# Transformer block with two feed-forward layers and differential and dilated attention

A Trainium2 kernel in Tile, and a series of changes to it. Each change is traced through the code, then its result is given.

The 512 tokens live in `xs` as four tiles of 128, token index 4p + j, and each is normed, transposed on TensorE and split into a high and a low F32R part in `xth` and `xtl`. Most matmuls run as three terms through `mm3`, accumulating in PSUM, where tags `p` and `s` own four banks each. `ffn` streams weights through pool `wp`, keeps the gated hidden layer in a pool named after its tag plus `h`, and adds the normed result back into `xs`. `mixers` projects, runs the dilated attention and then the differential attention as software pipelines, gates both results and projects them out. Semaphores and slot waits are derived from the tile accesses; `behind` only adds issue-order edges on one engine.

## The inputs

The reference program's inputs, by name, type and shape:

~~~text
x: float32 [1, 512, 1024]
positions: int32 [1, 512]
w_in: float32 [1, 1024, 7424]
lambda_q1: float32 [1, 64]
lambda_k1: float32 [1, 64]
lambda_q2: float32 [1, 64]
lambda_k2: float32 [1, 64]
g_subln: float32 [1, 128]
w_proj_a: float32 [1, 1024, 1024]
w_proj_b: float32 [1, 256, 1024]
w_out: float32 [1, 1024, 1024]
w_gu1: float32 [1, 1024, 5632]
w_down1: float32 [1, 2816, 1024]
w_gu2: float32 [1, 1024, 5632]
w_down2: float32 [1, 2816, 1024]
g_pre_ffn1: float32 [1, 1024]
g_post_ffn1: float32 [1, 1024]
g_pre_mix: float32 [1, 1024]
g_post_mix: float32 [1, 1024]
g_pre_ffn2: float32 [1, 1024]
g_post_ffn2: float32 [1, 1024]
~~~

## The kernel

This version passes the check below.

~~~python
import math
from contextlib import ExitStack, contextmanager
import numpy as np
import concourse.bass as bass
import concourse.tile as tile
from concourse import mybir
from concourse.masks import make_identity
from concourse._compat import with_exitstack
F32 = mybir.dt.float32
F32R = mybir.dt.float32r
I32 = mybir.dt.int32
AF = mybir.ActivationFunctionType
ALU = mybir.AluOpType
AX = mybir.AxisListType
P = 128
S = 512
NT = S // P
D = 1024
ND = D // P
FF = 2816
NF = FF // P
EPS = 1e-6
ROPE_THETA = 500000.0
ROT = 16
LAMBDA_INIT = 0.8 - 0.6 * math.exp(-0.3 * 0)
WARM = 9
SCALE = 1.0 / math.sqrt(64)
NEG = -1e30
C_QA, C_KA, C_VA, C_QD, C_KD, C_VD, C_GA, C_GB = 0, 1024, 2048, 3072, 3840, 4608, 5376, 6400
@with_exitstack
def kernel_body(
    ctx: ExitStack,
    tc: tile.TileContext,
    x, positions, w_in, lambda_q1, lambda_k1, lambda_q2, lambda_k2, g_subln,
    w_proj_a, w_proj_b, w_out, w_gu1, w_down1, w_gu2, w_down2,
    g_pre_ffn1, g_post_ffn1, g_pre_mix, g_post_mix, g_pre_ffn2, g_post_ffn2,
    inv_freq, dil_mask,
    out,
):
    nc = tc.nc
    x_v = x.rearrange("b (p j) d -> p j (b d)", j=NT)
    out_v = out.rearrange("b (p j) d -> p j (b d)", j=NT)
    w_in = w_in[0]
    w_gu1, w_gu2 = w_gu1[0], w_gu2[0]
    w_down1, w_down2 = w_down1[0], w_down2[0]
    w_proj_a, w_proj_b, w_out = w_proj_a[0], w_proj_b[0], w_out[0]
    cp = ctx.enter_context(tc.tile_pool(name="cp", bufs=1))
    wp = ctx.enter_context(tc.tile_pool(name="wp", bufs=4))
    sp = ctx.enter_context(tc.tile_pool(name="sp", bufs=4))
    mn = ctx.enter_context(tc.tile_pool(name="mn", bufs=1))
    ps = ctx.enter_context(tc.tile_pool(name="ps", bufs=4, space=bass.MemoryType.PSUM))
    cp.tile([P, 16], F32, name="fill0")
    ident = cp.tile([P, P], F32, name="ident")
    make_identity(nc, ident)
    xs = cp.tile([P, NT, D], F32, name="xs")
    xth = cp.tile([P, ND, S], F32R, name="xth")
    xtl = cp.tile([P, ND, S], F32R, name="xtl")
    def psum1(name):
        return ps.tile([P, 512], F32, tag="p", name=name, bufs=4)
    def psum2(name):
        return [ps.tile([P, 512], F32, tag="s", name=f"{name}_{i}", bufs=4) for i in range(2)]
    def split(hi, lo, src, eng=None):
        nc.scalar.copy(hi, src)
        (eng or nc.vector).tensor_tensor(out=lo, in0=src, in1=hi.bitcast(F32), op=ALU.subtract)
    def mm3(o, ah, al, bh, bl, first, last):
        nc.tensor.matmul(o, ah, bh, start=first, stop=False)
        nc.tensor.matmul(o, ah, bl, start=False, stop=False)
        nc.tensor.matmul(o, al, bh, start=False, stop=last)
    def wload(src, a, b, name):
        raw = wp.tile([P, a, b], F32, tag="wr", name=f"{name}_r", bufs=3)
        nc.sync.dma_start(raw[:], src.rearrange("(k p) c -> p k c", p=P))
        return raw
    def wsplit(raw, a, b, name, eng=None, pool=None):
        hi = (pool or wp).tile([P, a, b], F32R, tag="wh", name=f"{name}_h")
        lo = (pool or wp).tile([P, a, b], F32R, tag="wl", name=f"{name}_l")
        split(hi[:], lo[:], raw[:], eng)
        return hi, lo
    def wunit(src, a, b, name, eng=None, pool=None):
        return wsplit(wload(src, a, b, name), a, b, name, eng, pool)
    def gain(g, tag, on_chip=False):
        t = cp.tile([P, D], F32, tag=tag, name=tag)
        if on_chip:
            nc.scalar.dma_start(t[0:1, :], g)
            ones = sp.tile([P, 512], F32, tag="t", name="ones", bufs=6)
            nc.vector.memset(ones[0:1, :P], 1.0)
            for h in range(2):
                c = slice(h * 512, (h + 1) * 512)
                b = psum1(f"gb{h}")
                nc.tensor.matmul(b[:], ones[0:1, :P], t[0:1, c], start=True, stop=True)
                if h == 0:
                    nc.scalar.copy(t[:, c], b[:])
                else:
                    nc.vector.tensor_copy(t[:, c], b[:])
        else:
            nc.sync.dma_start(t[:], g.broadcast_to([P, D]))
        return t
    def latest(engine):
        return next(i for i in reversed(nc.cur_bb.bb.instructions) if i.engine == engine)
    @contextmanager
    def behind(*ins):
        with ExitStack() as st:
            for i in ins:
                st.enter_context(tc.issue_after(i))
            yield
    def elementwise():
        return latest(mybir.EngineType.DVE), latest(mybir.EngineType.Activation)
    def small(n, name, dt=F32):
        return mn.tile([P, n], dt, tag=f"{name}{n}", name=name, bufs=1 if name[:2] in ("ys", "pi", "pf", "ld", "ta", "bi", "ro", "gs", "nl") else 2 if n == 1 or name in ("orl", "os", "bv", "bi", "br") else 3)
    def newton(eng, v, r, n):
        t = small(n, "nt")
        eng.tensor_tensor(out=t[:], in0=r, in1=r, op=ALU.mult)
        eng.tensor_tensor(out=t[:], in0=t[:], in1=v, op=ALU.mult)
        eng.tensor_scalar(t[:], t[:], -0.5, 1.5, op0=ALU.mult, op1=ALU.add)
        r2 = small(n, "nr")
        eng.tensor_tensor(out=r2[:], in0=r, in1=t[:], op=ALU.mult)
        return r2
    class Rstd:
        def __init__(self, factor, name):
            f2 = 1.0 / (factor * factor)
            self.a, self.b = f2 / D, EPS * f2
            self.ss, self.v = small(2, name), small(1, name + "v")
        def half(self, h, src, table=False):
            nc.scalar.activation(junk[:], src, AF.Square, accum_out=self.ss[:, h:h + 1])
            if h == 0:
                nc.vector.tensor_scalar(self.v[:], self.ss[:, 0:1], self.a, self.b, op0=ALU.mult, op1=ALU.add)
                if table:
                    t = small(1, "tab")
                    nc.scalar.activation(t[:], self.v[:], AF.Sqrt)
        def get(self):
            r = small(1, "rr")
            nc.scalar.activation(r[:], self.ss[:, 1:2], AF.Sqrt, bias=self.v[:, 0:1], scale=self.a)
            v = small(1, "rv")
            nc.vector.tensor_scalar(v[:], self.ss[:, 1:2], self.a, self.v[:, 0:1], op0=ALU.mult, op1=ALU.add)
            nc.vector.reciprocal(r[:], r[:])
            t = small(1, "nt")
            nc.vector.scalar_tensor_tensor(
                out=t[:], in0=r[:], scalar=v[:, 0:1], in1=r[:], op0=ALU.mult, op1=ALU.mult)
            nc.vector.tensor_scalar(t[:], t[:], -0.5, 1.5, op0=ALU.mult, op1=ALU.add)
            r2 = small(1, "nr")
            nc.vector.tensor_tensor(out=r2[:], in0=r[:], in1=t[:], op=ALU.mult)
            return r2
    def rstd_bits(ss, n, width, factor):
        v = small(n, "bv")
        f2 = 1.0 / (factor * factor)
        nc.vector.tensor_scalar(v[:], ss, f2 / width, EPS * f2, op0=ALU.mult, op1=ALU.add)
        i = small(n, "bi", I32)
        nc.vector.tensor_scalar(i[:], v[:].bitcast(I32), 1, None, op0=ALU.logical_shift_right)
        r = small(n, "br", I32)
        nc.vector.tensor_scalar(r[:], i[:], -1.0, float(0x5F3759DF), op0=ALU.mult, op1=ALU.add)
        r = r[:].bitcast(F32)
        for _ in range(3):
            r = newton(nc.gpsimd, v[:], r, n)[:]
        return r
    junk = cp.tile([P, 512], mybir.dt.bfloat16, name="junk")
    def square_sum(acc, src, w):
        nc.scalar.activation(junk[:, :w], src, AF.Square, accum_out=acc)
    norms = [None] * NT
    def pre_norm(j, gb):
        rs = Rstd(1.0, "ss")
        for h in range(2):
            rs.half(h, xs[:, j, h * 512:(h + 1) * 512])
        r = rs.get()
        pts = psum2("xtp")
        for h in range(2):
            cs = slice(h * 512, (h + 1) * 512)
            xn = sp.tile([P, 512], F32, tag="xn", name="xn", bufs=2)
            nc.vector.scalar_tensor_tensor(
                out=xn[:], in0=xs[:, j, cs], scalar=r[:, 0:1], in1=gb[:, cs], op0=ALU.mult, op1=ALU.mult)
            norms[j] = elementwise()
            pt = pts[h]
            for k in range(4):
                nc.tensor.transpose(pt[:, k * P:(k + 1) * P], xn[:, k * P:(k + 1) * P], ident[:])
            o = (slice(None), slice(h * 4, h * 4 + 4), slice(j * P, (j + 1) * P))
            split(xth[o], xtl[o], pt[:].rearrange("p (k c) -> p k c", k=4))
    class Post:
        def __init__(self, g, factor):
            self.g, self.factor = g, factor
            self.yg = [None] * NT
            self.ss = [None] * NT
        def half(self, j, h, y, table=False):
            if h == 0:
                self.yg[j] = [None, None]
                self.ss[j] = Rstd(self.factor, f"ys{j}")
            yg = sp.tile([P, 512], F32, tag="t", name=f"yg{j}{h}", bufs=6)
            self.yg[j][h] = yg
            nc.vector.tensor_tensor(out=yg[:], in0=y, in1=self.g[:, h * 512:(h + 1) * 512], op=ALU.mult)
            self.ss[j].half(h, y, table)
        def finish(self, j, store=False):
            r = self.ss[j].get()
            for h in range(2):
                xh = xs[:, j, h * 512:(h + 1) * 512]
                nc.vector.scalar_tensor_tensor(
                    out=xh, in0=self.yg[j][h][:], scalar=r[:, 0:1], in1=xh, op0=ALU.mult, op1=ALU.add)
                if store:
                    nc.sync.dma_start(out_v[:, j, h * 512:(h + 1) * 512], xh)
    def natural_out(a, w, nk, tag, post, after):
        ys = [t[:] for i in range(2) for t in psum2(f"{tag}y{i}")]
        for u in range(nk // 2):
            wh, wl = wunit(w[u * 256:(u + 1) * 256, 0:512], 2, 512, f"{tag}0_{u}")
            for f in range(2):
                k = 2 * u + f
                for j in range(NT):
                    c = slice(j * P, (j + 1) * P)
                    mm3(ys[j], a(k)[0][:, c], a(k)[1][:, c], wh[:, f, :], wl[:, f, :], k == 0, k == nk - 1)
        for j in range(NT):
            post.half(j, 0, ys[j], table=j == NT - 1)
        zs = [psum1(f"{tag}z{j}")[:] for j in range(NT)]
        nu = nk // 2
        for u in range(nu - 4):
            wh, wl = wunit(w[u * 256:(u + 1) * 256, 512:1024], 2, 512, f"{tag}1_{u}")
            for f in range(2):
                k = 2 * u + f
                for j in range(NT):
                    c = slice(j * P, (j + 1) * P)
                    mm3(zs[j], a(k)[0][:, c], a(k)[1][:, c], wh[:, f, :], wl[:, f, :], k == 0, False)
        us = [wunit(w[u * 256:(u + 1) * 256, 512:1024], 2, 512, f"{tag}1_{u}") for u in range(nu - 4, nu)]
        for j in range(NT):
            c = slice(j * P, (j + 1) * P)
            for i, (wh, wl) in enumerate(us):
                for f in range(2):
                    k = 2 * (nu - 4 + i) + f
                    mm3(zs[j], a(k)[0][:, c], a(k)[1][:, c], wh[:, f, :], wl[:, f, :], k == 0, k == nk - 1)
            with behind(*(norms[j - 2] if after and j == NT - 1 else ())):
                post.half(j, 1, zs[j])
            post.finish(j, store=after is None)
            if after:
                after(j)
    def ffn_units(w_gu, tag, fp):
        def block(m, kh):
            c0 = m * FF + fp * 256
            name = f"{tag}g{fp}_{m}{kh}"
            return (lambda: wload(w_gu[kh * 512:(kh + 1) * 512, c0:c0 + 256], 4, 256, name),
                    lambda raw: wsplit(raw, 4, 256, name))
        return [block(m, kh) for m in range(2) for kh in range(2)]
    def ffn(w_gu, w_down, tag, post, after, first=None, aside=None):
        with tc.tile_pool(name=f"{tag}h", bufs=1, reuse_waits="tile") as hp:
            hth = hp.tile([P, NF, S], F32R, name="hth")
            htl = hp.tile([P, NF, S], F32R, name="htl")
            for fp in range(NF // 2):
                units = first if fp == 0 and first else [sp_(ld()) for ld, sp_ in ffn_units(w_gu, tag, fp)]
                acc = [psum1(f"{tag}a{fp}_{i}") for i in range(4)]
                for cols in ([slice(0, 256), slice(256, 512)] if fp == 0 else [slice(0, 512)]):
                    for m in range(2):
                        for kh in range(2):
                            wh, wl = units[m * 2 + kh]
                            for f in range(2):
                                for k4 in range(4):
                                    k = kh * 4 + k4
                                    c = slice(f * P, (f + 1) * P)
                                    mm3(acc[m * 2 + f][:, cols], wh[:, k4, c], wl[:, k4, c],
                                        xth[:, k, cols], xtl[:, k, cols], k == 0, k == ND - 1)
                for f in range(2):
                    sg = sp.tile([P, S], F32, tag="t", name="sg", bufs=6)
                    nc.scalar.activation(sg[:], acc[f][:], AF.Silu)
                    nc.vector.tensor_tensor(out=sg[:], in0=sg[:], in1=acc[2 + f][:], op=ALU.mult)
                    split(hth[:, fp * 2 + f, :], htl[:, fp * 2 + f, :], sg[:])
                if fp == 2 and aside:
                    aside()
            natural_out(lambda k: (hth[:, k, :], htl[:, k, :]), w_down, NF, tag + "d", post, after)
    def small_tables():
        rope, gsub, nlam = small(NT * 16, "rope"), small(1, "gsub"), small(1, "nlam")
        n = NT * 8
        scratch = sp.tile([P, 512], F32, tag="t", name="rt", bufs=6)
        def piece(i):
            return scratch[:, i * n:(i + 1) * n]
        pi = small(NT, "pi", I32)
        nc.sync.dma_start(pi[:], positions.rearrange("b (p j) -> p (b j)", j=NT))
        fr = piece(0)
        nc.sync.dma_start(fr, inv_freq)
        ab = sp.tile([P, 512], F32, tag="t", name="lq", bufs=6)
        for i, v in enumerate((lambda_q1, lambda_k1, lambda_q2, lambda_k2)):
            nc.sync.dma_start(ab[:, i * 64:(i + 1) * 64], v.broadcast_to([P, 64]))
        nc.sync.dma_start(gsub[:], g_subln.rearrange("a e -> e a"))
        pf = small(NT, "pf")
        nc.vector.tensor_copy(pf[:], pi[:])
        ang = piece(1)
        nc.vector.tensor_tensor(
            out=ang.rearrange("p (j f) -> p j f", j=NT), in0=fr.rearrange("p (j f) -> p j f", j=NT),
            in1=pf[:].unsqueeze(2).broadcast_to([P, NT, 8]), op=ALU.mult)
        a1 = piece(8)
        a2 = piece(2)
        split(a1.bitcast(F32R), a2, ang)
        parts, rest = [], 1.0 / (2.0 * math.pi)
        for _ in range(4):
            e = math.floor(math.log2(rest)) - 11
            b = math.floor(rest / 2.0 ** e) * 2.0 ** e
            parts.append(b)
            rest -= b
        magic = 1.5 * 2.0 ** 23
        def less_round(dst, src):
            t = piece(3)
            nc.vector.tensor_scalar(t, src, magic, None, op0=ALU.add)
            nc.vector.scalar_tensor_tensor(
                out=dst, in0=t, scalar=magic, in1=src, op0=ALU.subtract, op1=ALU.subtract)
        u = piece(4)
        nc.vector.memset(u, 0.0)
        for a, m in ((a2, 3), (a1, 4)):
            for b in reversed(parts[:m]):
                w = piece(5)
                nc.vector.tensor_scalar(w, a, b, None, op0=ALU.mult)
                less_round(w, w)
                nc.vector.tensor_tensor(out=u, in0=u, in1=w, op=ALU.subtract)
        for i, shift in enumerate((0.0, 0.25)):
            v = piece(6 if shift else 7)
            nc.vector.tensor_scalar(v, u, shift, None, op0=ALU.add)
            less_round(v, v)
            nc.scalar.activation(rope[:, i * n:(i + 1) * n], v, AF.Sin, scale=-6.2831850)
        e = []
        for i in range(2):
            a, b = ab[:, i * 128:i * 128 + 64], ab[:, i * 128 + 64:i * 128 + 128]
            nc.vector.tensor_mul(a, a, b)
            d = small(1, f"ld{i}")
            nc.vector.reduce_sum(d[:], a, axis=AX.X)
            nc.scalar.activation(d[:], d[:], AF.Exp)
            e.append(d)
        nc.vector.tensor_tensor(out=nlam[:], in0=e[1][:], in1=e[0][:], op=ALU.subtract)
        nc.vector.tensor_scalar(nlam[:], nlam[:], -LAMBDA_INIT, None, op0=ALU.add)
        return rope, gsub, nlam
    def mixers(mix, rope, gsub, nlam):
        seam = latest(mybir.EngineType.DVE)
        mp = mix.enter_context(tc.tile_pool(name="mp", bufs=1, reuse_waits="tile"))
        odh = mp.tile([P, 2, S], F32R, name="odh")
        odl = mp.tile([P, 2, S], F32R, name="odl")
        cosT = mp.tile([P, S], F32, name="cosT")
        sinT = mp.tile([P, S], F32, name="sinT")
        def tmp(name, dt=F32):
            return sp.tile([P, 512], dt, tag="t", name=name, bufs=6)
        def vproj(c0, cols, put, tag):
            nu = 8 * cols // 1024
            kk = ND // nu
            us = []
            accs = {}
            def token_half(j, h):
                if not us:
                    for u in range(nu):
                        with behind(*(norms[1] if u > 1 and tag == "vd0" else ())):
                            us.append(wunit(w_in[u * kk * P:(u + 1) * kk * P, c0:c0 + cols], kk, cols, f"{tag}{u}"))
                if h == 0:
                    accs[j] = psum1(f"{tag}a{j}")
                acc = accs[j]
                for u in range(h * nu // 2, (h + 1) * nu // 2):
                    wh, wl = us[u]
                    for i in range(kk):
                        k = u * kk + i
                        c = slice(j * P, (j + 1) * P)
                        mm3(acc[:, :cols], xth[:, k, c], xtl[:, k, c], wh[:, i, :], wl[:, i, :], k == 0, k == ND - 1)
                if h == 1:
                    nc.scalar.copy(put(j), acc[:, :cols])
            return [lambda j=j, h=h: token_half(j, h) for j in range(NT) for h in range(2)]
        def rope_tables(seam):
            for n, (dst, shift) in enumerate(((sinT, 0.0), (cosT, 0.25))):
                wide = tmp("wide")
                with behind(seam):
                    nc.vector.memset(wide[:], shift * 4.0)
                wv = wide[:].rearrange("p (j c d) -> p j c d", j=NT, c=2)
                tv = rope[:, n * NT * 8:(n + 1) * NT * 8].rearrange("p (j f) -> p j f", j=NT)
                for c in range(2):
                    if shift == 0.0:
                        nc.vector.tensor_scalar(wv[:, :, c, 0:8], tv, -1.0, None, op0=ALU.mult)
                    else:
                        nc.vector.tensor_copy(wv[:, :, c, 0:8], tv)
                    nc.vector.tensor_copy(wv[:, :, c, 8:16], tv)
                tp = psum1("rtp")
                for j in range(NT):
                    nc.tensor.transpose(tp[:, j * P:(j + 1) * P], wide[:, j * P:(j + 1) * P], ident[:])
                nc.scalar.copy(dst[:], tp[:])
        swap = list(range(8, 16)) + list(range(8)) + list(range(16, 32))
        def qkproj(c0, tag, dst=None, finish=None):
            wh, wl = wunit(w_in[:, c0:c0 + P], ND, P, tag, None if tag[2:] == "0" else nc.gpsimd)
            acc = psum1(f"{tag}a")
            def part(k0):
                for k in range(k0, k0 + 4):
                    mm3(acc[:], wh[:, k, :], wl[:, k, :], xth[:, k, :], xtl[:, k, :], k == 0, k == ND - 1)
                if k0 == 0:
                    return
                zc = dst or tmp("zc")
                sw = tmp("sw")
                nc.vector.stream_shuffle(sw[:], acc[:], swap)
                nc.vector.tensor_tensor(out=zc[:], in0=acc[:], in1=cosT[:], op=ALU.mult)
                nc.gpsimd.tensor_tensor(out=sw[:], in0=sw[:], in1=sinT[:], op=ALU.mult)
                nc.gpsimd.tensor_tensor(out=zc[:], in0=zc[:], in1=sw[:], op=ALU.add)
                if finish:
                    finish(zc)
            return [lambda: part(0), lambda: part(4)]
        half_rows = (slice(0, 64), slice(64, 128))
        def split_q(z, qh, ql, scale):
            nc.scalar.activation(qh, z, AF.Copy, scale=scale)
            nc.vector.scalar_tensor_tensor(
                out=ql, in0=z, scalar=scale, in1=qh.bitcast(F32), op0=ALU.mult, op1=ALU.subtract)
        def paired_scores(os, t, c):
            terms = (("qh", "kh"), ("qh", "kl"), ("ql", "kh"))
            for n, (q, k) in enumerate(terms):
                for i, r in enumerate(half_rows):
                    nc.tensor.matmul(os[i], t[q][r, c], t[k][r, :], start=n == 0, stop=n == len(terms) - 1)
        def pipeline(items, lag, fill, done=None):
            n_all = len(items)
            for n in range(n_all + lag):
                if n < n_all:
                    items[n][0]()
                if n >= lag:
                    items[n - lag][1]()
                for f in fill(n):
                    f()
                if n >= lag:
                    items[n - lag][2]()
                    if done:
                        done(n - lag)
        def gate_steps(cp_, alloc):
            us, acc, sg = {}, {}, {}
            def step(n, cb, f, u):
                if (n, u) not in us:
                    us[n, u] = wunit(w_in[u * 512:(u + 1) * 512, cb + cp_ * 256:cb + cp_ * 256 + 256], 4, 256, f"g{n}{cp_}{u}",
                                     None if cp_ else nc.gpsimd)
                wh, wl = us[n, u]
                if u == 0:
                    acc[n, f] = psum1(f"g{n}{cp_}{f}")
                for i in range(4):
                    k = u * 4 + i
                    c = slice(f * P, (f + 1) * P)
                    mm3(acc[n, f][:], wh[:, i, c], wl[:, i, c], xth[:, k, :], xtl[:, k, :], k == 0, k == ND - 1)
                if u == 1:
                    sg[n, f] = alloc(f"sg{n}{f}")
                    nc.scalar.activation(sg[n, f][:], acc[n, f][:], AF.Sigmoid)
            return [lambda n=n, cb=cb, f=f, u=u: step(n, cb, f, u)
                    for n, cb in (("a", C_GA), ("b", C_GB)) for f in range(2) for u in range(2)], sg
        vp = mix.enter_context(tc.tile_pool(name="vp", bufs=2, reuse_waits="tile"))
        with tc.tile_pool(name="bp", bufs=1, reuse_waits="tile") as bp:
            vd = bp.tile([P, NT, 768], F32, name="vd")
            for f in vproj(C_VD, 512, lambda j: vd[:, j, 0:512], "vd0"):
                f()
            for f in vproj(C_VD + 512, 256, lambda j: vd[:, j, 512:768], "vd1"):
                f()
            mask = bp.tile([P, 9 * P], F32, name="mask")
            nc.sync.dma_start(mask[:], dil_mask)
            rope_tables(seam)
            odn = bp.tile([P, NT, 256], F32, name="odn")
            def pair_proj(sp_):
                steps, t = [], {}
                for g in (1, 2, 0):
                    for n, c in (("q", C_QD), ("k", C_KD)):
                        c0 = c + (2 * g + sp_) * P
                        nm = f"d{n}{sp_}{g}"
                        def make(g=g, n=n, c0=c0, nm=nm):
                            if g == 0:
                                h, l = (bp.tile([P, S], F32R, tag=n + p, name=p + nm, bufs=1) for p in "hl")
                                t[n + "h"], t[n + "l"] = h, l
                                t[n, g, "s"] = qkproj(c0, nm, finish=lambda z: split(h[:], l[:], z[:]))
                            else:
                                z = bp.tile([P, S], F32, tag="zf", name=nm, bufs=6)
                                t[n, g] = z
                                t[n, g, "s"] = qkproj(c0, nm, dst=z)
                            t[n, g, "s"][0]()
                        steps.append(make)
                        steps.append(lambda g=g, n=n: t[n, g, "s"][1]())
                return steps, t
            def pair_attention(sp_, t):
                st = {}
                def products(j):
                    c = slice(j * P, (j + 1) * P)
                    st["sc"] = sc = [psum2(f"dsc{i}") for i in range(2)]
                    paired_scores([sc[i][0][:] for i in range(2)], t, c)
                    for g in (1, 2):
                        for i in range(2):
                            r = half_rows[i]
                            nc.tensor.matmul(sc[i][1][:, (g - 1) * P:g * P], t["q", g][r, c], t["k", g][r, c],
                                             start=True, stop=True)
                def scores(j, i):
                    if i == 0:
                        products(j)
                    sc = st["sc"][i]
                    e = bp.tile([P, 768], F32, tag="e", name="de", bufs=3)
                    m2 = small(2, "dm")
                    for n, (lo, hi, m0) in enumerate(((0, 512, (3 - j) * P), (512, 768, 7 * P))):
                        nc.vector.tensor_tensor_reduce(
                            out=e[:, lo:hi], in0=sc[n][:, :hi - lo], in1=mask[:, m0:m0 + hi - lo], scale=1.0, scalar=NEG,
                            op0=ALU.add, op1=ALU.max, accum_out=m2[:, n:n + 1])
                    nm = small(1, "dn")
                    nc.vector.tensor_scalar(nm[:], m2[:, 0:1], m2[:, 1:2], -SCALE, op0=ALU.max, op1=ALU.mult)
                    l = small(1, "dl")
                    nc.scalar.activation(e[:], e[:], AF.Exp, bias=nm[:, 0:1], scale=SCALE, accum_out=l[:])
                    rl = small(1, "dr")
                    nc.vector.reciprocal(rl[:], l[:])
                    st[j, i] = (e, rl)
                def turn(j, i):
                    e, rl = st[j, i]
                    et = bp.tile([P, 768], F32, tag="et", name="det", bufs=2)
                    for lo, hi in ((0, 4), (4, 6)):
                        tp = psum1("dtp")
                        for b in range(lo, hi):
                            nc.tensor.transpose(tp[:, (b - lo) * P:(b - lo + 1) * P], e[:, b * P:(b + 1) * P], ident[:])
                        nc.scalar.copy(et[:, lo * P:hi * P], tp[:, :(hi - lo) * P])
                    st[j, i] = (et, rl)
                def values(j, i):
                    s_ = 2 * sp_ + i
                    et, rl = st[j, i]
                    o = psum1("dod")
                    for b in range(6):
                        g, kt = (0, b) if b < 4 else (b - 3, j)
                        hd = 4 * g + s_
                        nc.tensor.matmul(o[:, :64], et[:, b * P:(b + 1) * P], vd[:, kt, hd * 64:hd * 64 + 64],
                                         start=b == 0, stop=b == 5)
                    nc.vector.tensor_scalar(odn[:, j, s_ * 64:s_ * 64 + 64], o[:, :64], rl[:, 0:1], None, op0=ALU.mult)
                return [tuple(lambda f=f, j=j, i=i: f(j, i) for f in (scores, turn, values))
                        for j in range(NT) for i in range(2)]
            def pair_out(sp_):
                tp = psum1("dot")
                for j in range(NT):
                    nc.tensor.transpose(tp[:, j * P:(j + 1) * P], odn[:, j, sp_ * P:(sp_ + 1) * P], ident[:])
                split(odh[:, sp_, :], odl[:, sp_, :], tp[:])
            s0, t0 = pair_proj(0)
            for f in s0:
                f()
            s1, t1 = pair_proj(1)
            va = [vp.tile([P, NT, 512], F32, tag="v", name=f"va{i}") for i in range(2)]
            vf = vproj(C_VA, 512, lambda j: va[0][:, j, :], "va0")
            vf += vproj(C_VA + 512, 512, lambda j: va[1][:, j, :], "va1")
            fills = [s1[2 * n:2 * n + 2] for n in range(6)]
            fills += [vf[2 * n:2 * n + 2] for n in range(4)] + [vf[n:n + 1] for n in range(8, 16)]
            pipeline(pair_attention(0, t0) + pair_attention(1, t1), 2, lambda n: fills[n],
                     lambda n: pair_out(n // 8) if n % 8 == 7 else None)
        op_ctx = mix.enter_context(ExitStack())
        op = op_ctx.enter_context(tc.tile_pool(name="op", bufs=1, reuse_waits="tile"))
        oal = op.tile([P, 8, S], F32R, name="oal")
        oa_hi = [op.tile([P, 4, S], F32R, name="oah0"), None]
        with tc.tile_pool(name="dp", bufs=1, reuse_waits="tile") as dp:
            def head_proj(h):
                steps, t = [], {}
                for n, c in (("q", C_QA), ("k", C_KA)):
                    nm = f"a{n}{h}"
                    def make(n=n, c=c, nm=nm):
                        hi, lo = (dp.tile([P, S], F32R, tag=n + p, name=p + nm, bufs=2) for p in "hl")
                        t[n + "h"], t[n + "l"] = hi, lo
                        t[n, "s"] = qkproj(c + h * P, nm, finish=lambda z: (
                            split_q(z[:], hi[:], lo[:], SCALE) if n == "q" else split(hi[:], lo[:], z[:])))
                        t[n, "s"][0]()
                    steps += [make, lambda n=n: t[n, "s"][1]()]
                return steps, t
            def head_attention(h, t):
                st = {}
                def scores(js):
                    scs = [psum2("sc") for _ in js]
                    for j, sc in zip(js, scs):
                        paired_scores([sc[i][:] for i in range(2)], t, slice(j * P, (j + 1) * P))
                    for j, sc in zip(js, scs):
                        softmax(j, sc)
                def softmax(j, sc):
                    m = small(2, "am")
                    for i in range(2):
                        nc.vector.reduce_max(m[:, i:i + 1], sc[i][:], axis=AX.X, negate=True)
                    e = [dp.tile([P, 512], F32, tag="e", name="ae", bufs=5), dp.tile([P, 512], F32, tag="e1", name="ae1", bufs=2)]
                    if j == 0:
                        st["l"] = small(NT, "al")
                    l = (st["l"][:, j:j + 1], small(1, "al")[:])
                    for i in range(2):
                        nc.scalar.activation(e[i][:], sc[i][:], AF.Exp, bias=m[:, i:i + 1], accum_out=l[i])
                    r1 = small(1, "ar")
                    nc.vector.reciprocal(r1[:], l[1])
                    nc.vector.scalar_tensor_tensor(
                        out=r1[:], in0=r1[:], scalar=l[0], in1=nlam[:], op0=ALU.mult, op1=ALU.mult)
                    nc.vector.scalar_tensor_tensor(
                        out=e[0][:], in0=e[1][:], scalar=r1[:, 0:1], in1=e[0][:], op0=ALU.mult, op1=ALU.add)
                    st[j] = e[0]
                def turn(js):
                    for j in js:
                        turn_one(j)
                def turn_one(j):
                    tp = psum1("atp")
                    for kt in range(NT):
                        nc.tensor.transpose(tp[:, kt * P:(kt + 1) * P], st[j][:, kt * P:(kt + 1) * P], ident[:])
                    st[j] = dp.tile([P, S], F32, tag="at", name="at", bufs=2)
                    nc.scalar.copy(st[j][:], tp[:])
                def values(js):
                    for j in js:
                        values_one(j)
                def values_one(j):
                    if j == 0:
                        st["o"] = psum1("ao")
                    for kt in range(NT):
                        nc.tensor.matmul(st["o"][:, j * P:(j + 1) * P], st[j][:, kt * P:(kt + 1) * P],
                                         va[h // 4][:, kt, (h % 4) * P:(h % 4 + 1) * P], start=kt == 0, stop=kt == NT - 1)
                    if j == NT - 1:
                        norm()
                def norm():
                    o = st["o"]
                    rl = small(NT, "orl")
                    nc.vector.reciprocal(rl[:], st["l"][:])
                    ss = small(NT, "os")
                    for j in range(NT):
                        square_sum(ss[:, j:j + 1], o[:, j * P:(j + 1) * P], P)
                    for _ in range(2):
                        nc.vector.tensor_tensor(out=ss[:], in0=ss[:], in1=rl[:], op=ALU.mult)
                    r = rstd_bits(ss[:], NT, P, 1.0 - LAMBDA_INIT)
                    nc.gpsimd.tensor_tensor(out=r, in0=r, in1=rl[:], op=ALU.mult)
                    on = dp.tile([P, 512], F32, tag="on", name="on", bufs=1)
                    nc.vector.tensor_tensor(
                        out=on[:].rearrange("p (j e) -> p j e", j=NT), in0=o[:].rearrange("p (j e) -> p j e", j=NT),
                        in1=r.unsqueeze(2).broadcast_to([P, NT, P]), op=ALU.mult)
                    st["on"] = on
                def out_turn():
                    if h == 4:
                        oa_hi[1] = vp.tile([P, 4, S], F32R, tag="v", name="oah1")
                    oh = oa_hi[h // 4][:, h % 4, :]
                    tp = psum1("aot")
                    for j in range(NT):
                        nc.tensor.transpose(tp[:, j * P:(j + 1) * P], st["on"][:, j * P:(j + 1) * P], ident[:])
                    nc.scalar.activation(oh, tp[:], AF.Copy, scale=gsub[:, 0:1])
                    nc.vector.scalar_tensor_tensor(
                        out=oal[:, h, :], in0=tp[:], scalar=gsub[:, 0:1], in1=oh.bitcast(F32),
                        op0=ALU.mult, op1=ALU.subtract)
                return [tuple(lambda f=f, js=js: f(js) for f in (scores, turn, values)) for js in ((0, 1), (2, 3))], out_turn
            proj, ts = [], []
            for h in range(8):
                sn, tn = head_proj(h)
                proj += sn
                ts.append(tn)
            AHEAD = 8
            for f in proj[:AHEAD]:
                f()
            items, outs = [], []
            for h in range(8):
                it, o = head_attention(h, ts[h])
                items += it
                outs.append(o)
            def fill(n):
                fs = []
                fs += proj[AHEAD + n:AHEAD + n + 1]
                if n >= 8 and n % 4 == 1:
                    fs.append(outs[n // 4 - 2])
                if 24 <= n < 32:
                    fs.append(gates0[n - 24])
                if n >= 32:
                    fs += gates1[2 * n - 64:2 * n - 62]
                return fs
            gates0, sg0 = gate_steps(0, tmp)
            gates1, sg1 = gate_steps(1, lambda name: tmp(name) if name.startswith("sga") else gtile(name))
            pipeline(items, 1, lambda n: [f for m in (2 * n, 2 * n + 1) for f in fill(m)])
            outs[6]()
        ep = mix.enter_context(tc.tile_pool(name="ep", bufs=1, side="right", reuse_waits="tile"))
        mh = [vp.tile([P, 4, S], F32R, tag="v", name="mh0"), ep.tile([P, 4, S], F32R, name="mh1")]
        ml = ep.tile([P, ND, S], F32R, name="ml")
        ep.tile([P, 56], F32, name="fill1")
        def pieces(w, c0, nk, a, tag):
            us = [wunit(w[u * 512:min(nk * P, (u + 1) * 512), c0:c0 + 256], min(4, nk), 256, f"{tag}{u}")
                  for u in range((nk + 3) // 4)]
            def go(acc):
                for u, (wh, wl) in enumerate(us):
                    for f in range(2):
                        for i in range(min(4, nk)):
                            k = u * 4 + i
                            c = slice(f * P, (f + 1) * P)
                            mm3(acc[f], wh[:, i, c], wl[:, i, c], a(k)[0], a(k)[1], k == 0, k == nk - 1)
            return go
        with tc.tile_pool(name="gp", bufs=1, reuse_waits="tile") as gp:
            def gtile(name):
                return gp.tile([P, S], F32, tag="g", name=name, bufs=4)
            sg = sg0
            for cp_ in range(4):
                c0 = cp_ * 256
                sg_next = None
                if cp_ < 3:
                    if cp_ == 0:
                        steps, sg_next = gates1[4:], sg1
                    else:
                        steps, sg_next = gate_steps(cp_ + 1, gtile if cp_ % 2 == 0 else tmp)
                    for i, f in enumerate(steps):
                        f()
                        if cp_ == 0 and i == 1:
                            outs[7]()
                for n, w, nk, a in (("b", w_proj_b, 2, lambda k: (odh[:, k, :], odl[:, k, :])),
                                    ("a", w_proj_a, 8, lambda k: (oa_hi[k // 4][:, k % 4, :], oal[:, k, :]))):
                    acc = psum2(f"p{n}{cp_}")
                    accs = [a_[:] for a_ in acc]
                    pieces(w, c0, nk, a, f"p{n}{cp_}")(accs)
                    for f in range(2):
                        g = sg[n, f]
                        nc.vector.tensor_tensor(out=g[:], in0=g[:], in1=accs[f], op=ALU.mult)
                for f in range(2):
                    ct = 2 * cp_ + f
                    g = sg["a", f]
                    nc.vector.tensor_tensor(out=g[:], in0=g[:], in1=sg["b", f][:], op=ALU.add)
                    split(mh[ct // 4][:, ct % 4, :], ml[:, ct, :], g[:])
                sg = sg_next
        op_ctx.close()
        xp = mix.enter_context(tc.tile_pool(name="xp", bufs=4, reuse_waits="tile"))
        post2 = Post(gain(g_post_mix, "gpost"), 1.0)
        g_pre3 = gain(g_pre_ffn2, "gpre")
        us = [[wunit(w_out[u * 256:(u + 1) * 256, h * 512:(h + 1) * 512], 2, 512, f"wo{h}_{u}", pool=xp if h else wp)
               for u in range(4)] for h in range(2)]
        for j in range(NT):
            c = slice(j * P, (j + 1) * P)
            for h in range(2):
                y = psum1(f"wy{j}{h}")
                for k in range(ND):
                    wh, wl = us[h][k // 2]
                    mm3(y[:], mh[k // 4][:, k % 4, c], ml[:, k, c], wh[:, k % 2, :], wl[:, k % 2, :], k == 0, k == ND - 1)
                post2.half(j, h, y[:], table=j == 0)
            post2.finish(j)
            pre_norm(j, g_pre3)
    g_pre = gain(g_pre_ffn1, "gpre", on_chip=True)
    warm = psum1("warm")
    for _ in range(WARM):
        nc.tensor.matmul(warm[:, :P], ident[:], ident[:], start=True, stop=True)
    one = small(1, "one")
    nc.vector.memset(one[:], 1.0)
    nc.scalar.activation(one[:], one[:], AF.Sqrt)
    nc.sync.dma_start(xs[:, 0, :], x_v[:, 0, :])
    nc.sync.dma_start(xs[:, 1, :], x_v[:, 1, :])
    steps = ffn_units(w_gu1, "f1", 0)
    raws = [ld() for ld, _ in steps[:3]]
    for j in range(2, NT):
        nc.sync.dma_start(xs[:, j, :], x_v[:, j, :])
    pre_norm(0, g_pre)
    at0 = elementwise()
    pre_norm(1, g_pre)
    at1 = elementwise()
    with behind(*at0):
        first = [steps[0][1](raws[0])]
    with behind(*at1):
        first += [sp_(r) for (_, sp_), r in zip(steps[1:], raws[1:])]
        first.append(steps[3][1](steps[3][0]()))
        pre_norm(2, g_pre)
        pre_norm(3, g_pre)
    post1 = Post(gain(g_post_ffn1, "gpost"), 0.5)
    g_pre2 = gain(g_pre_mix, "gpre")
    tables = []
    ffn(w_gu1, w_down1, "f1", post1, lambda j: pre_norm(j, g_pre2), first,
        lambda: tables.extend(small_tables()))
    with ExitStack() as mix:
        mixers(mix, *tables)
    post3 = Post(gain(g_post_ffn2, "gpost"), 0.5)
    ffn(w_gu2, w_down2, "f2", post3, None)
_INS = ['x', 'positions', 'w_in', 'lambda_q1', 'lambda_k1', 'lambda_q2', 'lambda_k2', 'g_subln',
        'w_proj_a', 'w_proj_b', 'w_out', 'w_gu1', 'w_down1', 'w_gu2', 'w_down2',
        'g_pre_ffn1', 'g_post_ffn1', 'g_pre_mix', 'g_post_mix', 'g_pre_ffn2', 'g_post_ffn2']
_OUTS = [((1, 512, 1024), 'float32')]
def _constants():
    p = np.arange(P)
    inv = ROPE_THETA ** (-np.arange(0, ROT, 2) / ROT)
    inv_freq = np.tile(inv.astype(np.float32), (P, NT))
    dp = p[:, None] - p[None, :]
    blocks = [np.abs(4 * dp + dj) <= 64 for dj in range(3, -4, -1)] + [np.abs(dp) <= 64, dp % 4 == 0]
    full = np.concatenate(blocks, axis=1)
    return inv_freq, np.where(full, 0.0, NEG).astype(np.float32)
def kernel(**inputs):
    import concourse.bacc as _bacc
    import concourse.tile as _tile
    from concourse.bass_utils import run_bass_kernel_spmd as _run
    nc = _bacc.Bacc("TRN2", target_bir_lowering=False, num_devices=1)
    arrays, args = {}, []
    named = [(name, np.ascontiguousarray(inputs[name])) for name in _INS]
    inv_freq, dil_mask = _constants()
    named += [("inv_freq", inv_freq), ("dil_mask", dil_mask)]
    for name, a in named:
        arrays[f"in_{name}_dram"] = a
        args.append(nc.dram_tensor(f"in_{name}_dram", a.shape, mybir.dt.from_np(a.dtype), kind="ExternalInput").ap())
    for i, (shape, dtype) in enumerate(_OUTS):
        dt = mybir.dt.from_np(np.dtype(dtype))
        args.append(nc.dram_tensor(f"out_{i}_dram", shape, dt, kind="ExternalOutput").ap())
    with _tile.TileContext(nc, schedule_with_timeline_sim=True) as tc:
        kernel_body(tc, *args)
    r = _run(nc, [arrays], core_ids=[0])
    return r.results[0]["out_0_dram"]
~~~

## The check

Each version is built for the chip and then run in the instruction-level simulator with its race detector on. The run must end, and the outputs must be finite and agree with the reference within bounds. A version can fail by a data race (a PSUM bank conflict among them), a semaphore race, a deadlock, NaN or inf, wrong values, a read of memory that it has not written, or a refusal by the build. The simulator fills memory that was never written with NaN and refuses most reads of bytes that still belong to an earlier tile. Tile gives a tile its slot at its first write; tiles of one tag take their slots in the order in which the code first writes them, while other ready work may be reordered; a deadlock over slots is found when the kernel is built.

## Change 1, to the kernel above

~~~diff
--- before.py
+++ after.py
@@ -23,7 +23,7 @@
 ROPE_THETA = 500000.0
 ROT = 16
 LAMBDA_INIT = 0.8 - 0.6 * math.exp(-0.3 * 0)
-WARM = 9
+WARM = 5
 SCALE = 1.0 / math.sqrt(64)
 NEG = -1e30
 C_QA, C_KA, C_VA, C_QD, C_KD, C_VD, C_GA, C_GB = 0, 1024, 2048, 3072, 3840, 4608, 5376, 6400
@@ -77,23 +77,19 @@
         return hi, lo
     def wunit(src, a, b, name, eng=None, pool=None):
         return wsplit(wload(src, a, b, name), a, b, name, eng, pool)
-    def gain(g, tag, on_chip=False):
+    def gain(g, tag):
         t = cp.tile([P, D], F32, tag=tag, name=tag)
-        if on_chip:
-            nc.scalar.dma_start(t[0:1, :], g)
-            ones = sp.tile([P, 512], F32, tag="t", name="ones", bufs=6)
-            nc.vector.memset(ones[0:1, :P], 1.0)
-            for h in range(2):
-                c = slice(h * 512, (h + 1) * 512)
-                b = psum1(f"gb{h}")
-                nc.tensor.matmul(b[:], ones[0:1, :P], t[0:1, c], start=True, stop=True)
-                if h == 0:
-                    nc.scalar.copy(t[:, c], b[:])
-                else:
-                    nc.vector.tensor_copy(t[:, c], b[:])
-        else:
-            nc.sync.dma_start(t[:], g.broadcast_to([P, D]))
+        nc.sync.dma_start(t[:], g.broadcast_to([P, D]))
         return t
+    def gain_row(g, tag):
+        t = cp.tile([P, D], F32, tag=tag, name=tag)
+        nc.scalar.dma_start(t[0:1, :], g)
+        ones = sp.tile([P, 512], F32, tag="t", name="ones", bufs=6)
+        nc.vector.memset(ones[0:1, :P], 1.0)
+        bs = [psum1(f"gb{h}") for h in range(2)]
+        for h in range(2):
+            nc.tensor.matmul(bs[h][:], ones[0:1, :P], t[0:1, h * 512:(h + 1) * 512], start=True, stop=True)
+        return t, bs
     def latest(engine):
         return next(i for i in reversed(nc.cur_bb.bb.instructions) if i.engine == engine)
     @contextmanager
@@ -160,18 +156,39 @@
         for h in range(2):
             rs.half(h, xs[:, j, h * 512:(h + 1) * 512])
         r = rs.get()
-        pts = psum2("xtp")
-        for h in range(2):
+        def normed(h):
             cs = slice(h * 512, (h + 1) * 512)
             xn = sp.tile([P, 512], F32, tag="xn", name="xn", bufs=2)
             nc.vector.scalar_tensor_tensor(
                 out=xn[:], in0=xs[:, j, cs], scalar=r[:, 0:1], in1=gb[:, cs], op0=ALU.mult, op1=ALU.mult)
             norms[j] = elementwise()
-            pt = pts[h]
+            return xn
+        turned(j, normed)
+    def spread_norm(j, spread, after):
+        rs = Rstd(1.0, "ss")
+        xns = []
+        for h in range(2):
+            xh = xs[:, j, h * 512:(h + 1) * 512]
+            with behind(*after):
+                rs.half(h, xh)
+                xns.append(sp.tile([P, 512], F32, tag="t", name=f"xg{h}", bufs=6))
+                nc.vector.tensor_tensor(out=xns[h][:], in0=xh, in1=spread[h][:], op=ALU.mult)
+        with behind(latest(mybir.EngineType.DVE)):
+            r = rs.get()
+        for h in range(2):
+            nc.vector.tensor_scalar(xns[h][:], xns[h][:], r[:, 0:1], None, op0=ALU.mult)
+        return xns, latest(mybir.EngineType.DVE)
+    def turned(j, xn):
+        pts = psum2("xtp")
+        marks = []
+        for h in range(2):
+            x_, pt = xn(h), pts[h]
             for k in range(4):
-                nc.tensor.transpose(pt[:, k * P:(k + 1) * P], xn[:, k * P:(k + 1) * P], ident[:])
+                nc.tensor.transpose(pt[:, k * P:(k + 1) * P], x_[:, k * P:(k + 1) * P], ident[:])
             o = (slice(None), slice(h * 4, h * 4 + 4), slice(j * P, (j + 1) * P))
             split(xth[o], xtl[o], pt[:].rearrange("p (k c) -> p k c", k=4))
+            marks.append(elementwise())
+        return marks
     class Post:
         def __init__(self, g, factor):
             self.g, self.factor = g, factor
@@ -183,8 +200,8 @@
                 self.ss[j] = Rstd(self.factor, f"ys{j}")
             yg = sp.tile([P, 512], F32, tag="t", name=f"yg{j}{h}", bufs=6)
             self.yg[j][h] = yg
+            self.ss[j].half(h, y, table)
             nc.vector.tensor_tensor(out=yg[:], in0=y, in1=self.g[:, h * 512:(h + 1) * 512], op=ALU.mult)
-            self.ss[j].half(h, y, table)
         def finish(self, j, store=False):
             r = self.ss[j].get()
             for h in range(2):
@@ -696,27 +713,33 @@
                 post2.half(j, h, y[:], table=j == 0)
             post2.finish(j)
             pre_norm(j, g_pre3)
-    g_pre = gain(g_pre_ffn1, "gpre", on_chip=True)
+    g_pre, g_spread = gain_row(g_pre_ffn1, "gpre")
     warm = psum1("warm")
     for _ in range(WARM):
         nc.tensor.matmul(warm[:, :P], ident[:], ident[:], start=True, stop=True)
     one = small(1, "one")
     nc.vector.memset(one[:], 1.0)
     nc.scalar.activation(one[:], one[:], AF.Sqrt)
-    nc.sync.dma_start(xs[:, 0, :], x_v[:, 0, :])
+    for h in range(2):
+        nc.sync.dma_start(xs[:, 0, h * 512:(h + 1) * 512], x_v[:, 0, h * 512:(h + 1) * 512])
     nc.sync.dma_start(xs[:, 1, :], x_v[:, 1, :])
     steps = ffn_units(w_gu1, "f1", 0)
     raws = [ld() for ld, _ in steps[:3]]
     for j in range(2, NT):
         nc.sync.dma_start(xs[:, j, :], x_v[:, j, :])
-    pre_norm(0, g_pre)
-    at0 = elementwise()
-    pre_norm(1, g_pre)
-    at1 = elementwise()
-    with behind(*at0):
+    xn0, scaled = spread_norm(0, g_spread, ())
+    xn1, scaled = spread_norm(1, g_spread, (scaled,))
+    with behind(scaled):
+        at0 = turned(0, lambda h: xn0[h])
+        at1 = turned(1, lambda h: xn1[h])
+    with behind(at1[0][0], at0[0][1]):
         first = [steps[0][1](raws[0])]
-    with behind(*at1):
-        first += [sp_(r) for (_, sp_), r in zip(steps[1:], raws[1:])]
+    with behind(*at1[1]):
+        first.append(steps[1][1](raws[1]))
+    with behind(*elementwise()):
+        for h in range(2):
+            nc.scalar.copy(g_pre[:, h * 512:(h + 1) * 512], g_spread[h][:])
+        first.append(steps[2][1](raws[2]))
         first.append(steps[3][1](steps[3][0]()))
         pre_norm(2, g_pre)
         pre_norm(3, g_pre)
~~~

The change keeps the broadcast first gain in PSUM as `g_spread`, norms token tiles 0 and 1 through `spread_norm` and `turned`, and fills `g_pre` later. Two things are to be checked: whether the two `g_spread` banks of tag `p` hold until their last read and free before `ffn` needs its `acc` banks, and whether the `behind` edges form no cycle with data and slot waits.

Tag `p` has four slots: `gb0`, `gb1` and `warm` take three, and the four `acc` tiles of `fp == 0` follow. The banks of `g_spread` are read by `tensor_tensor` in both `spread_norm` calls and last by `nc.scalar.copy(g_pre[:, h * 512:(h + 1) * 512], g_spread[h][:])`. All these readers are written before `ffn`, and none needs an `acc` result. The banks therefore hold until the copies, and the later `acc` tiles get them afterwards. The copies fill all 128 partitions of `g_pre` before `pre_norm(2, g_pre)` reads it.

Each `behind` argument is an instruction already in the list, because `latest` searches backwards, so its edges run from earlier to later code. Data waits do too. In tag `t`, `ones` and four `xg` tiles use five of six slots. In tag `s`, `pre_norm(2, g_pre)` reuses the banks of `turned(0, ...)`, whose splits are written earlier. The fourth `wr` load waits for the split of `raws[0]`, also earlier. With every edge pointing forward, no cycle exists.

Verdict: it passes the check.

Result: the version passed the check.

## Change 2, on top of change 1

~~~diff
--- before.py
+++ after.py
@@ -260,12 +260,17 @@
                     for m in range(2):
                         for kh in range(2):
                             wh, wl = units[m * 2 + kh]
-                            for f in range(2):
-                                for k4 in range(4):
-                                    k = kh * 4 + k4
-                                    c = slice(f * P, (f + 1) * P)
-                                    mm3(acc[m * 2 + f][:, cols], wh[:, k4, c], wl[:, k4, c],
-                                        xth[:, k, cols], xtl[:, k, cols], k == 0, k == ND - 1)
+                            terms = ((wh, xth), (wh, xtl), (wl, xth))
+                            for ts in ([(t,) for t in terms] if cols.stop == 256 else [terms]):
+                                for f in range(2):
+                                    for k4 in range(4):
+                                        k = kh * 4 + k4
+                                        c = slice(f * P, (f + 1) * P)
+                                        for w_, x_ in ts:
+                                            nc.tensor.matmul(
+                                                acc[m * 2 + f][:, cols], w_[:, k4, c], x_[:, k, cols],
+                                                start=k == 0 and w_ is wh and x_ is xth,
+                                                stop=k == ND - 1 and w_ is wl)
                 for f in range(2):
                     sg = sp.tile([P, S], F32, tag="t", name="sg", bufs=6)
                     nc.scalar.activation(sg[:], acc[f][:], AF.Silu)
@@ -727,19 +732,14 @@
     raws = [ld() for ld, _ in steps[:3]]
     for j in range(2, NT):
         nc.sync.dma_start(xs[:, j, :], x_v[:, j, :])
-    xn0, scaled = spread_norm(0, g_spread, ())
-    xn1, scaled = spread_norm(1, g_spread, (scaled,))
-    with behind(scaled):
-        at0 = turned(0, lambda h: xn0[h])
-        at1 = turned(1, lambda h: xn1[h])
-    with behind(at1[0][0], at0[0][1]):
+    pre_norm(0, g_pre)
+    at0 = elementwise()
+    pre_norm(1, g_pre)
+    at1 = elementwise()
+    with behind(*at0):
         first = [steps[0][1](raws[0])]
-    with behind(*at1[1]):
-        first.append(steps[1][1](raws[1]))
-    with behind(*elementwise()):
-        for h in range(2):
-            nc.scalar.copy(g_pre[:, h * 512:(h + 1) * 512], g_spread[h][:])
-        first.append(steps[2][1](raws[2]))
+    with behind(*at1):
+        first += [sp_(r) for (_, sp_), r in zip(steps[1:], raws[1:])]
         first.append(steps[3][1](steps[3][0]()))
         pre_norm(2, g_pre)
         pre_norm(3, g_pre)
~~~

The change issues the `fp == 0` first-column-half matmuls in `ffn` term by term, and returns token tiles 0 and 1 to `pre_norm` with `g_pre`. Two things are to be checked: whether each column half of an `acc` bank gets `start` only on its first matmul, and whether all partitions of `g_pre` are written before `pre_norm` reads them.

Each `acc` tile is 512 fp32 columns, one 2 KiB bank. In columns 0 to 255 the terms run one after another, and `start=k == 0 and w_ is wh and x_ is xth` is true once per bank, on the first of its 24 matmuls. Columns 256 to 511 get one more `start`. By the Trainium skill's PSUM page this clears written-bits, not data, and the first half is already complete, so the sums stand.

In the version it starts from, `gain_row` writes `g_pre` only through `nc.scalar.dma_start(t[0:1, :], g)`, one partition. The broadcast to 128 partitions goes into the two PSUM tiles `bs`, and only `nc.scalar.copy(g_pre[:, h * 512:(h + 1) * 512], g_spread[h][:])` carried it into `g_pre`.

The diff deletes those copies and calls `pre_norm(0, g_pre)`. There `scalar_tensor_tensor` takes `in1=gb[:, cs]`, 128 partitions by 512 columns. Partition 0 comes from the DMA; partitions 1 to 127 have no writer anywhere before it. This first norm reads 127 unwritten rows of `gpre`.

Verdict: it reads memory that it has not written, or goes out of bounds.

Result: the version read memory that it had not written, or went out of bounds.

~~~text
RuntimeError: Attempt to read data for sbuf tensor gpre_80 (id: 11) accessed memory that's partially uninitialized
~~~

## Change 3, on top of change 1

~~~diff
--- before.py
+++ after.py
@@ -260,12 +260,17 @@
                     for m in range(2):
                         for kh in range(2):
                             wh, wl = units[m * 2 + kh]
-                            for f in range(2):
-                                for k4 in range(4):
-                                    k = kh * 4 + k4
-                                    c = slice(f * P, (f + 1) * P)
-                                    mm3(acc[m * 2 + f][:, cols], wh[:, k4, c], wl[:, k4, c],
-                                        xth[:, k, cols], xtl[:, k, cols], k == 0, k == ND - 1)
+                            terms = ((wh, xth), (wh, xtl), (wl, xth))
+                            for ts in ([(t,) for t in terms] if cols.stop == 256 else [terms]):
+                                for f in range(2):
+                                    for k4 in range(4):
+                                        k = kh * 4 + k4
+                                        c = slice(f * P, (f + 1) * P)
+                                        for w_, x_ in ts:
+                                            nc.tensor.matmul(
+                                                acc[m * 2 + f][:, cols], w_[:, k4, c], x_[:, k, cols],
+                                                start=k == 0 and w_ is wh and x_ is xth,
+                                                stop=k == ND - 1 and w_ is wl)
                 for f in range(2):
                     sg = sp.tile([P, S], F32, tag="t", name="sg", bufs=6)
                     nc.scalar.activation(sg[:], acc[f][:], AF.Silu)
@@ -720,8 +725,7 @@
     one = small(1, "one")
     nc.vector.memset(one[:], 1.0)
     nc.scalar.activation(one[:], one[:], AF.Sqrt)
-    for h in range(2):
-        nc.sync.dma_start(xs[:, 0, h * 512:(h + 1) * 512], x_v[:, 0, h * 512:(h + 1) * 512])
+    nc.sync.dma_start(xs[:, 0, :], x_v[:, 0, :])
     nc.sync.dma_start(xs[:, 1, :], x_v[:, 1, :])
     steps = ffn_units(w_gu1, "f1", 0)
     raws = [ld() for ld, _ in steps[:3]]
~~~

The change issues the `fp == 0` first-column-half matmuls in `ffn` term by term, and loads `xs[:, 0, :]` with one DMA instead of two. Two things are to be checked: whether `start` on the second column half leaves the finished first half of each `acc` bank intact, and whether both halves read by `spread_norm(0, ...)` wait for the single load.

One `acc` tile is [128, 512] fp32, exactly one bank. For columns 0 to 255 it receives 3 terms times 8 values of `k`, 24 matmuls; `start` holds only for `wh`, `xth`, `k == 0`, which is issued first, so the other 23 add. Columns 256 to 511 receive 24 more, again with one leading `start`. The Trainium skill's PSUM page says that flag clears written-bits over the whole bank but leaves the data. Accesses to the same bank are kept in code order, so the first half has its 24 sums by then, and no later matmul of that tile touches columns 0 to 255. Its values stay intact for `AF.Silu` and the multiply.

`nc.sync.dma_start(xs[:, 0, :], x_v[:, 0, :])` writes all 1,024 columns. `spread_norm(0, g_spread, ())` reads columns 0 to 511 and 512 to 1,023 through `rs.half` and `tensor_tensor`. Both ranges overlap that one write, so each reader depends on its full completion. `Post.finish` overwrites `xs` only much later.

Verdict: it passes the check.

Result: the version passed the check.

## Change 4, on top of change 3

~~~diff
--- before.py
+++ after.py
@@ -49,7 +49,7 @@
     sp = ctx.enter_context(tc.tile_pool(name="sp", bufs=4))
     mn = ctx.enter_context(tc.tile_pool(name="mn", bufs=1))
     ps = ctx.enter_context(tc.tile_pool(name="ps", bufs=4, space=bass.MemoryType.PSUM))
-    cp.tile([P, 16], F32, name="fill0")
+    cp.tile([P, 32], F32, name="fill0")
     ident = cp.tile([P, P], F32, name="ident")
     make_identity(nc, ident)
     xs = cp.tile([P, NT, D], F32, name="xs")
@@ -101,7 +101,7 @@
     def elementwise():
         return latest(mybir.EngineType.DVE), latest(mybir.EngineType.Activation)
     def small(n, name, dt=F32):
-        return mn.tile([P, n], dt, tag=f"{name}{n}", name=name, bufs=1 if name[:2] in ("ys", "pi", "pf", "ld", "ta", "bi", "ro", "gs", "nl") else 2 if n == 1 or name in ("orl", "os", "bv", "bi", "br") else 3)
+        return mn.tile([P, n], dt, tag=f"{name}{n}", name=name, bufs=1 if name[:2] in ("ys", "pi", "pf", "ld", "ta", "bi") else 2 if n == 1 or name in ("orl", "os", "bv", "bi", "br") else 3)
     def newton(eng, v, r, n):
         t = small(n, "nt")
         eng.tensor_tensor(out=t[:], in0=r, in1=r, op=ALU.mult)
@@ -725,7 +725,8 @@
     one = small(1, "one")
     nc.vector.memset(one[:], 1.0)
     nc.scalar.activation(one[:], one[:], AF.Sqrt)
-    nc.sync.dma_start(xs[:, 0, :], x_v[:, 0, :])
+    for h in range(2):
+        nc.sync.dma_start(xs[:, 0, h * 512:(h + 1) * 512], x_v[:, 0, h * 512:(h + 1) * 512])
     nc.sync.dma_start(xs[:, 1, :], x_v[:, 1, :])
     steps = ffn_units(w_gu1, "f1", 0)
     raws = [ld() for ld, _ in steps[:3]]
~~~

The change widens `fill0` to 32 columns, gives `rope`, `gsub` and `nlam` the default buffer counts in `small`, and loads `xs[:, 0, :]` in two DMAs. Two things are to be checked: whether the enlarged `cp` and `mn` leave room for every pool open at the SBUF peak, and whether each half of `xs[:, 0, :]` has landed before `spread_norm` reads it.

Per partition, `cp` holds `fill0` 128 bytes, `ident` 512, three 16,384-byte tiles, `junk` 1,024 and two gains of 4,096: 59,008. `wp` holds 3 + 4 + 4 slots of 4,096: 45,056. `sp` holds 6 + 2 slots of 2,048: 16,384. In `mn` each tile is padded to 32 bytes. Without "ro", "gs" and "nl" in the list, `rope` gets three slots of 256 and `gsub` and `nlam` two of 32 each; the other tags need 62 slots of 32. That makes 768 + 128 + 1,984 = 2,880.

These four pools are open throughout and sum to 123,328 bytes. The Trainium skill's SBUF page leaves 224 − 16 = 208 KiB, or 212,992 bytes, so at most 89,664 remain. In `ffn`, `hth` and `htl` take 22 × 512 × 4 = 45,056 each, 90,112 together.

The two loads of `xs[:, 0, :]` write disjoint halves, and `rs.half(h, xh)` depends on the load of its own half, so that place holds. The pool `f1h` lacks at least 448 bytes per partition and cannot be placed.

Verdict: the build refuses it.

Result: the version was refused by the build.

~~~text
ValueError: Not enough space for pool "f1h" with 88 kb per partition, max_allocated=0 in MemoryType.SB. There was 87.40625 kb per partition left
  Pool allocated at kernel.py:253
  line 788, in kernel: kernel_body(tc, *args)
~~~
